# A change to a kernel

A Trainium2 kernel in raw Bass. Each change is traced through the code before it is run; then its result is given, and at the end why.

## The inputs

From the reference program:

~~~python
D_MODEL = 1024
BATCH = 1
SEQ = 256
DEPTH = 2
HEAD_DIM = 64
MOBA_HEADS = D_MODEL // (2 * HEAD_DIM)
NSA_HEADS = D_MODEL // (2 * HEAD_DIM)
NSA_KV_GROUPS = 2
NSA_HPG = NSA_HEADS // NSA_KV_GROUPS
MOBA_BLOCK = 256
MOBA_TOPK = 3
CMP_LEN = 32
CMP_STRIDE = 16
SLC_BLOCK = 64
SLC_TOPN = 16
WINDOW = 512
Q_CHUNK = 128
RMS_EPS = 1e-6
NEG = -1e9
FORCE_BONUS = 1e4
MOBA_W = MOBA_HEADS * HEAD_DIM
NSA_W = NSA_HEADS * HEAD_DIM
KV_W = NSA_KV_GROUPS * HEAD_DIM
SPLITS = [MOBA_W] * 4 + [NSA_W] + [KV_W] * 6 + [3 * NSA_HEADS] + [NSA_W]
D_IN = sum(SPLITS)
GRID_W = 64
NA_HEADS = 16
NA_HEAD_DIM = D_MODEL // NA_HEADS
NA_WIN_H = 8
NA_WIN_W = 16
MLA_HEADS = 16
MLA_Q_LORA = D_MODEL // 4
MLA_KV_LORA = D_MODEL // 8
MLA_NOPE = 64
MLA_ROPE = 32
MLA_V = 64
ROPE_THETA = 10000.0
Q_BLOCK = 128
FFN_DIM = 2816
N_EXPERTS = 8
TOP_K = 2
EXPERT_DIM = 1792
NORM_EPS = 1e-6
_drawn_inputs = setup_inputs
def setup_inputs(seed=0):
    out = dict(first_inputs(seed))
    for name, value in second_inputs(seed + 1).items():
        if name != "x":
            out[name + "_2"] = value
    return out
def setup_inputs(seed=0):
    import zlib
    import numpy as np
    out = dict(_drawn_inputs(seed))
    spreads = {}
    factors = {'pe_k': 8.0,
     'na_rpb_2': 8.0,
     'mla_q_norm_2': 8.0,
     'mla_kv_norm_2': 8.0,
     'final_norm_2': 5.639}
    for name, (base, spread) in spreads.items():
        noise = np.random.default_rng([zlib.crc32(name.encode()), seed]).standard_normal(out[name].shape)
        drawn = base * np.exp(spread * noise) if base else spread * noise
        out[name] = __import__('jax').numpy.asarray(drawn.astype(out[name].dtype))
    for name, factor in factors.items():
        out[name] = (out[name] * factor).astype(out[name].dtype)
    return out
~~~

## The kernel

This version passes the check below. Parts that the changes do not touch are left out, as marked.

~~~python
from contextlib import ExitStack
import numpy as np
import concourse.bass as bass
from concourse import mybir
F32 = mybir.dt.float32
F32R = mybir.dt.float32r
ALU = mybir.AluOpType
ACT = mybir.ActivationFunctionType
AX_X = mybir.AxisListType.X
P = 128
D = 1024
S = 256
MT = S // P
KT = D // P
HD = 64
STEP = 2048
RAW = 6
SPL = 3
EPS = 1e-6
FAR = 1e12
QS = HD ** -0.5
MS = 96 ** -0.5
NEXP = 8
FFN_SLOTS = 11
MOE_SLOTS = 7
MOE_LAG = 3
T_CMP = 15
PHASES = ["pre", "lay0", "lay1", "na", "ffn", "mla", "rt", "go", "moe", "more", "end"]
MORE = 2 * S // (P + 1)
ROUNDS = NEXP + MORE
REPS = {"moe": NEXP, "more": MORE}
KIND = {"lay0": "lay", "lay1": "lay"}
LAY_FEAT = (0, 1, 4, 5)
LAY_PAIRS = 24
LAY_TICKS = LAY_PAIRS + 1
LAY_FILL = [(1, 2) if i % 4 == 3 and i < 16 else (1, 1) for i in range(18)] + [(0, 0)] * (LAY_TICKS - 18)
LAY_ADA = {8: 2, 9: 3, 11: 4, 14: 5}
LAY_OUT = {19: 2, 20: 2, 21: 2, 22: 2}
def lay_steps_before(tick):
    pieces = sum(a + b for a, b in LAY_FILL[:tick])
    out = sum(n for t, n in LAY_OUT.items() if t < tick)
    return 6 + pieces // 4 + (out >= 6) + (out >= 8)
def lay_slots_before(tick):
# ... lines 44 to 55 stand in the diff
    halves = dict(zip((2, 3, 4, 5, 7, 8, 9, 10, 11, 12, 13, 14), (x for j in range(6) for x in ada_steps(j))))
    out = []
    for n in range(20):
        out.append(("w", n))
        if n in halves:
# ... lines 61 to 73 stand in the diff
        out += [("w", n), ("w", n + 1)] + ada_steps(s)
        n += 2
        if s >= 1:
            out.append(("w", n))
            n += 1
    return out + ada_steps(FFN_SLOTS) + [("w", n)]
STEPS = {
    "pre": [x for j in range(6) for x in ada_steps(j)],
    "lay0": layer_steps(),
    "lay1": layer_steps(),
    "na": na_steps(),
    "ffn": ffn_steps(),
    "mla": [("w", i) for i in range(9)],
    "moe": [("w", i) for i in range(3 * MOE_SLOTS)],
    "more": [("w", i) for i in range(3 * MOE_SLOTS)],
}
STEPS = {p: STEPS.get(p, []) for p in PHASES}
SPLITS = {p: sum(x[0] == "w" for x in STEPS[p]) for p in PHASES}
NSTEPS = sum(len(STEPS[p]) * REPS.get(p, 1) for p in PHASES if p != "more")
def ffn_up(s):
    return 0 if s == 0 else 3 * s - 1
def ffn_down(s):
    return 3 * s + 4 if s < FFN_SLOTS - 1 else 3 * FFN_SLOTS - 1
def moe_up(s):
    return 2 * s if s < MOE_LAG else 3 * s - MOE_LAG
def moe_down(s):
    return min(3 * s + 2 * MOE_LAG + 2, 2 * MOE_SLOTS + s)
def ring_plan(size, lengths):
    place, need, start = {}, {}, 0
    owner = [None] * size
    total = 0
    for p in PHASES:
        n, reps = lengths[p], REPS.get(p, 1)
        pad = -n % size if reps > 1 else 0
        place[p] = [(start + i) % size for i in range(n)]
        need[p] = [None] * n
        for _ in range(reps):
            for i in range(n):
                last = owner[place[p][i]]
                if last is not None:
                    k = last + 1 - total
                    need[p][i] = k if need[p][i] is None else max(need[p][i], k)
                owner[place[p][i]] = total + i
            total += n
        start = (start + n + pad) % size
    return place, need
RAW_AT, RAW_NEED = ring_plan(RAW, {p: len(STEPS[p]) for p in PHASES})
SPL_AT, SPL_NEED = ring_plan(SPL, SPLITS)
STEP_OF_SPLIT = {p: [i for i, x in enumerate(STEPS[p]) if x[0] == "w"] for p in PHASES}
COUNTS = {
    "act": {"ffn": 22},
    "act_hi": {"ffn": 22, "moe": 7, "more": 7},
    "act_lo": {"moe": 7, "more": 7},
    "act_tok": {"moe": 7, "more": 7},
    "act_turned": {"moe": 7, "more": 7},
    "ada_sum": {"pre": 6, "lay": 6, "na": 6, "ffn": 12},
    "bank0": {"lay": 5, "na": 3, "ffn": 8},
    "bank1": {"lay": 4, "na": 3, "ffn": 7},
    "bank2": {"lay": 4, "na": 3, "ffn": 7},
    "bank3": {"pre": 6, "lay": 6, "na": 6, "ffn": 12},
    "bank5": {"lay": 1, "na": 1},
    "bank6": {"lay": 1, "na": 1},
    "bank7": {"lay": 1, "na": 1},
    "brow": {"pre": 1, "lay": 1, "na": 1, "ffn": 2},
    "c": {"mla": 2},
    "c_f": {"mla": 1},
    "c_hi": {"mla": 1},
    "c_t": {"mla": 1},
    "cexp": {"lay": 1},
    "chosen": {"rt": 1},
    "ck_in": {"lay": 1},
    "clogits": {"lay": 1},
    "cmp1": {"lay": 1},
    "cmp2": {"lay": 1},
    "cmp_act": {"lay": 1},
    "cmp_kv": {"lay": 3},
    "cmp_tanh": {"lay": 1},
    "cmp_u": {"lay": 1},
    "cn": {"mla": 4},
    "consts": {"pre": 2},
# ... lines 154 to 271 left out
    def at(self, name, k, unit=1):
        v = self.sg.value(name, self.phase, self.rep, k)
        assert not isinstance(v, int) or v > 0, (name, self.phase, k, v)
        return self.sg.sem(name), v * unit
# ... lines 276 to 283 left out
def build(nc, dram):
    ctx = ExitStack()
    with ctx:
        at = [nc.sbuf_base + (-nc.sbuf_base) % 64]
# ... lines 288 to 295 left out
        wh = sb("w_hi", [P, SPL, STEP], F32R)
        wl = sb("w_lo", [P, SPL, STEP], F32R)
# ... lines 298 to 380 left out
        row_no, before, token = rc[:, 0:S], rc[:, S:S + P], rc[:, S + P:S + P + MT]
# ... lines 382 to 444 left out
        def attention_units():
            out = []
            groups = [(b, m) for b in (0, 1) for m in range(2)]
            for gi, (b, m) in enumerate(groups):
                for h in range(8):
                    u = dict(group=gi, branch=b, m=m, col=h, nk=S)
# ... lines 451 to 461 left out
        def na_pairs():
            out = []
            for half in range(2):
                for m in range(MT):
                    for j in range(4):
                        p = 4 * half + j
                        first = 2 * 64 if m == 0 else 0
                        out.append(dict(
# ... lines 470 to 475 left out
        def lay_pairs():
            out = []
            for gi, (b, m) in enumerate([(b, m) for b in ("sel", "win", "moba") for m in range(2)]):
                nk = (m + 1) * P
                tok = slice(m * P, (m + 1) * P)
                for j in range(4):
                    u = dict(group=gi, branch=b, m=m, first=j == 0, nk=nk)
# ... lines 483 to 500 left out
        LAY_BANK = (0, 1, 2, 5, 6, 7) + (0, 1, 2, 0, 1, 2, 0, 1, 2, 0)
        def lay_uses(q):
            return sum(b == LAY_BANK[q] for b in LAY_BANK[:q + 1])
# ... lines 504 to 507 left out
        def uses_to(use):
            return sum(gbank(q) == gbank(use) for q in range(use + 1))
        block = ctx.enter_context(nc.Block())
        @block.sync
        def _(sp):
# ... lines 513 to 551 left out
        def _(pool):
# ... lines 553 to 568 left out
            for name, n in (("x", MT), ("y", 1), ("split_used", SPL)):
                for _ in range(n):
# ... lines 571 to 630 left out
        def _(pe):
# ... lines 632 to 680 left out
            def tok_slot(n, banks, width, first=True, fresh=False):
                for _ in tok_pieces(n, banks, width, first, fresh):
                    pass
            def feat_slot(n, banks, order=(0, 1, 2, 3), fresh=False):
                for _ in feat_pieces(n, banks, order, fresh):
# ... lines 686 to 758 left out
            def layer(l):
# ... lines 760 to 837 left out
                def projections():
                    for s in range(3, 8):
                        b = LAY_BANK[2 * s:2 * s + 2]
                        yield from feat_pieces(2 * s, b) if s in LAY_FEAT else tok_pieces(2 * s, b, 512)
# ... lines 842 to 870 left out
                feat_slot(0, LAY_BANK[0:2], fresh=True)
                feat_slot(2, LAY_BANK[2:4])
                ada(0)
                tok_slot(4, LAY_BANK[4:6], 280)
                ada(1)
                pe.wait_ge(*e.at("lc_in", 0, 16))
                for b in LAY_BANK[1:6]:
                    pe.wait_ge(*e.at(f"bank{b}", 1))
                scores(0)
                fill, out = projections(), out_nsa()
                for i in range(LAY_TICKS):
                    if i == 15:
                        pe.wait_ge(*e.at(f"bank{LAY_BANK[10]}", lay_uses(10)))
                        pe.wait_ge(*e.at(f"bank{LAY_BANK[11]}", lay_uses(11)))
                    if i == 17:
                        pe.wait_ge(*e.at(f"bank{LAY_BANK[12]}", lay_uses(12)))
                        pe.wait_ge(*e.at(f"bank{LAY_BANK[13]}", lay_uses(13)))
# ... lines 888 to 916 left out
                    for _ in range(LAY_FILL[i][0]):
                        next(fill)
                    for _ in range(LAY_OUT.get(i, 0) // 2):
                        next(out)
                    if i < LAY_PAIRS:
                        turn_probs(i)
                    for _ in range(LAY_FILL[i][1]):
                        next(fill)
                    for _ in range(LAY_OUT.get(i, 0) // 2):
                        next(out)
# ... lines 927 to 1028 left out
                    expert()
                count = overfull(pe)
                with pe.Fori(0, MORE) as rep:
                    e.enter("more", rep)
                    with pe.If(count > rep):
                        expert()
                e.enter("end")
                t.matmul(PS[:, 3, 0:1], ident, ones[:, 0:1], start=True, stop=True).then_inc(*e.inc("downs_done"))
            e.enter("pre")
            pe.wait_ge(*e.at("par_in", 1, 16))
            pe.wait_ge(*e.at("consts", 2))
            for j in range(6):
                ada(j)
            for l in range(2):
                layer(l)
            def neighbourhood():
                e.enter("na")
                used.clear()
                def scores(i):
                    u = NAPAIRS[i]
                    if i >= 2:
                        pe.wait_ge(*e.at("logits", 2 * (i - 1)))
                    t.matmul(PS[:, PS_S[i % 2], :].rearrange("p (a k) -> p a k", a=2), u["q"], u["k"],
                             start=True, stop=True).then_inc(*e.inc("scores"))
                def turn_probs(i):
                    pe.wait_ge(*e.at("probs", 2 * (i + 1)))
                    if i >= 1:
                        pe.wait_ge(*e.at("pt", i))
                    for c in range(4):
                        last = t.transpose(PS[:, PS_PT, c * P:(c + 1) * P], lgp[:, i % 3, c * P:(c + 1) * P], ident)
                    last.then_inc(*e.inc("probs_t"))
                def values(i):
                    u = NAPAIRS[i]
                    pe.wait_ge(*e.at("pt", i + 1))
                    if u["first"] and u["group"] >= 1:
                        pe.wait_ge(*e.at("o_used", u["group"]))
                    for a in range(2):
                        h = 2 * (u["pair"] % 4) + a
                        for c in range(2):
                            last = t.matmul(PS[:, PS_O, h * HD:(h + 1) * HD],
                                            ptn[:, i % 2, (2 * a + c) * P:(2 * a + c + 1) * P], u["v"][a][c],
                                            start=c == 0, stop=c == 1)
                    last.then_inc(*e.inc("pv"))
                def turn_o(m, bank):
                    for q in range(4):
                        last = t.transpose(PS[:, bank, q * P:(q + 1) * P], nao[:, m, q * P:(q + 1) * P], ident)
                    last.then_inc(*e.inc("turned"))
                def projections():
                    for s in range(3, 6):
                        b = LAY_BANK[2 * s:2 * s + 2]
                        yield from feat_pieces(2 * s, b) if s < 5 else tok_pieces(2 * s, b, 512)
                def out_first():
                    for m in range(MT):
                        pe.wait_ge(*e.at("h", 5 + m))
                        for c in range(2):
                            w = arrived(12 + c)
                            b = 2 * m + c
                            bank_free(b)
                            for k in range(4):
                                lhs = [a[:, k, m * P:(m + 1) * P] for a in (hh, hl)]
                                last = mm3(PS[:, b, :], lhs, [a[:, k * 512:(k + 1) * 512] for a in w], k == 0, False)
                                if m == 1 and k == 3:
                                    last.then_inc(*e.inc("split_used"))
                                if k % 2 == 1:
                                    yield
                def out_second(m):
                    pe.wait_ge(*e.at("h", 7 + m))
                    for c in range(2):
                        w = arrived(14 + c)
                        for k in range(4):
                            lhs = [a[:, 4 + k, m * P:(m + 1) * P] for a in (hh, hl)]
                            last = mm3(PS[:, 2 * m + c, :], lhs, [a[:, k * 512:(k + 1) * 512] for a in w],
                                       False, k == 3)
                        if m == 1:
                            last.then_inc(*e.inc("split_used"))
                    if m == 0:
                        last.then_inc(*e.inc("out_m0"))
                pe.wait_ge(*e.at("xn", 2))
                turn(xn_n, 0)
                tok_slot(0, LAY_BANK[0:2], 512, fresh=True)
# ... lines 1109 to 1123 stand in the diff
                        scores(i + 1)
                    if i == 8:
                        pe.wait_ge(*e.at("o_used", 1))
                        pe.wait_ge(*e.at("bank3", 4))
                        turn_o(0, 3)
                    if i == 10:
                        pe.wait_ge(*e.at("h", 5))
                    if i in NA_ADA:
                        ada(NA_ADA[i])
                    if i == 11:
                        pe.wait_ge(*e.at("o_used", 2))
                        pe.wait_ge(*e.at("bank3", 5))
                        turn_o(1, 3)
                    if i == 13:
                        pe.wait_ge(*e.at("h", 6))
                    if i == 15:
                        pe.wait_ge(*e.at("o_used", 3))
                        pe.wait_ge(*e.at("logits", 2 * 15))
                        turn_o(0, 4)
                    if i >= 3 and NAPAIRS[i - 2]["first"]:
                        values(i - 2)
                    for _ in range(NA_FILL[i][0]):
                        next(fill)
                    for _ in range(NA_OUT.get(i, 0) // 2):
                        next(out)
                    if i < NA_PAIRS:
                        turn_probs(i)
                    for _ in range(NA_FILL[i][1]):
                        next(fill)
                    for _ in range(NA_OUT.get(i, 0) - NA_OUT.get(i, 0) // 2):
                        if i == 16:
                            pe.wait_ge(*e.at("h", 7))
                        next(out)
                    if i == 1 or i >= 1 and not NAPAIRS[i - 1]["first"]:
                        values(i - 1)
                out_second(0)
                pe.wait_ge(*e.at("o_used", 4))
                turn_o(1, 5)
                out_second(1)
            neighbourhood()
            e.enter("ffn")
            used.clear()
            pe.wait_ge(*e.at("xn", 2))
            turn(xn_f, 0)
            pe.wait_ge(*e.at("h", 4))
            ffn()
            e.enter("mla")
            used.clear()
            pe.wait_ge(*e.at("xn", 2))
            turn(xn_m, 0)
            pe.wait_ge(*e.at("h", 4))
            tok_slot(0, (0, 1), 416, first=False)
            pe.wait_ge(*e.at("cn", 4))
            for k in range(4):
                for m in range(MT):
                    last = t.transpose(PS[:, 4 + k // 2, ((k % 2) * 2 + m) * P:((k % 2) * 2 + m + 1) * P],
                                       cn[:, m, k * P:(k + 1) * P], ident)
            last.then_inc(*e.inc("c_t"))
            pe.wait_ge(*e.at("c", 2))
            for half in range(2):
                w = arrived(2 + half)
                if half == 0:
                    pe.wait_ge(*e.at("down_used", 2))
                for f in range(8):
                    b = 4 * half + f // 2
                    for k in range(2):
                        lhs = [a[:, k * D + f * P:k * D + (f + 1) * P] for a in w]
                        last = mm3(PS[:, b, (f % 2) * S:(f % 2 + 1) * S], lhs, (hh[:, k, :], hl[:, k, :]),
                                   k == 0 and f % 2 == 0, k == 1)
                last.then_inc(*e.inc("split_used"))
            w = arrived(4)
            pe.wait_ge(*e.at("mq", 4))
            for f in range(8):
                lhs = [a[:, f * P:(f + 1) * P] for a in w]
                last = mm3(PS[:, f // 2, (f % 2) * S:(f % 2 + 1) * S], lhs, (hh[:, 2, :], hl[:, 2, :]),
                           f % 2 == 0, True)
            last.then_inc(*e.inc("mk_sum"))
            pe.wait_ge(*e.at("mr", 2))
            for m in range(MT):
                lhs = [a[:, 2, m * P:(m + 1) * P] for a in (hh, hl)]
                for c in range(2):
                    rhs = [a[:, D + c * 512:D + (c + 1) * 512] for a in w]
                    last = mm3(PS[:, 4 + 2 * m + c, :], lhs, rhs, True, True)
            last.then_inc(*e.inc("split_used"))
            pe.wait_ge(*e.at("mkv", 5))
            attention(UNITS)
            pe.wait_ge(*e.at("o_used", 4))
            turn(mo, 1)
            out_proj(5)
            e.enter("rt")
            used.clear()
            pe.wait_ge(*e.at("xn", 2))
            turn(xn_f, 0)
            pe.wait_ge(*e.at("h", 4))
            pe.wait_ge(*e.at("router_lo", 1))
            for kt in range(KT):
                last = mm3(PS[0:NEXP, 0, 0:S], [w[:, kt * NEXP:(kt + 1) * NEXP] for w in (wrh, wrl)],
                           (hh[:, kt, :], hl[:, kt, :]), kt == 0, kt == KT - 1)
# ... lines 1222 to 1229 left out
        def _(act):
# ... lines 1231 to 1233 left out
            def hi_to(n):
                for i in range(done[0], min(n, SPLITS[e.phase])):
                    step = STEP_OF_SPLIT[e.phase][i]
                    r = RAW_AT[e.phase][step]
                    act.wait_ge(*e.at(f"raw_in{r}", sum(q == r for q in RAW_AT[e.phase][:step + 1]), 16))
# ... lines 1239 to 1246 left out
            def squares(xn):
# ... lines 1248 to 1254 left out
                if SPLITS[e.phase]:
                    hi_to(SPL)
# ... lines 1257 to 1321 left out
            def ffn():
                for s in range(FFN_SLOTS):
                    n = ffn_up(s)
                    hi_to(n + 2 + SPL)
# ... lines 1326 to 1338 left out
                    if s >= 1:
# ... lines 1340 to 1342 left out
                        hi_to(ffn_down(s - 1) + 1 + SPL)
# ... lines 1344 to 1366 left out
            def expert(block):
# ... lines 1368 to 1374 left out
                for s in range(MOE_SLOTS):
                    n = moe_up(s)
                    hi_to(n + 1 + SPL)
                    summed(n)
                    a.activation(hb[:, s % 2, :], PS[:, s % 2, 0:S], ACT.Tanh, scale=0.5).then_inc(*e.inc("tanh"))
                    hi_to(n + 2 + SPL)
# ... lines 1381 to 1420 left out
            def layer(l):
# ... lines 1422 to 1429 left out
                def scaled_q(s, dst, table):
                    act.wait_ge(*e.at("lc_in", 0, 16))
                    for f in range(4):
                        b = LAY_BANK[2 * s + f // 2]
# ... lines 1434 to 1437 left out
                def out_rows(s, dst):
                    for m in range(MT):
                        b = LAY_BANK[2 * s + m]
                        a.activation(dst[:, m, :], PS[:, b, 0:dst.shape[2]], ACT.Copy).then_inc(*e.inc(f"bank{b}"))
                def slot(s):
                    summed(2 * s)
                    if s == 0:
                        if l == 0:
                            act.wait_ge(*e.at("zeros", 0))
                        b = LAY_BANK[1]
# ... lines 1448 to 1457 left out
                    if s == 5:
                        for i in range(2):
                            b = LAY_BANK[2 * s + i]
# ... lines 1461 to 1467 left out
                    if s in (3, 7):
# ... lines 1469 to 1471 left out
                        for m in range(MT):
                            a.activation(z[:, m, :], PS[:, LAY_BANK[2 * s + m], :], ACT.Tanh,
# ... lines 1474 to 1502 left out
                for m in range(MT):
                    act.wait_ge(*e.at(f"bank{LAY_BANK[4 + m]}", 1))
# ... lines 1505 to 1508 left out
                for i in range(LAY_TICKS):
# ... lines 1510 to 1539 left out
                    hi_to(lay_steps_before(i) + SPL)
# ... lines 1541 to 1552 left out
            def neighbourhood():
# ... lines 1554 to 1559 left out
                def slot(s):
                    summed(2 * s)
                    if s in (1, 3):
                        for i in range(2):
                            b = LAY_BANK[2 * s + i]
# ... lines 1565 to 1567 left out
                    elif s in (2, 4):
                        act.wait_ge(*e.at("zeros_na", s // 2))
                        for i in range(2):
                            b = LAY_BANK[2 * s + i]
# ... lines 1572 to 1577 left out
                    else:
                        c = 0 if s == 0 else 512
                        for m in range(MT):
                            b = LAY_BANK[2 * s + m]
# ... lines 1582 to 1608 left out
                for i in range(NA_TICKS):
# ... lines 1610 to 1613 left out
                    for s in range(max(na_steps_before(i) // 2, 3), na_steps_before(i + 1) // 2):
                        slot(s)
                    if i in NA_ADA:
                        ada_out(NA_ADA[i], 0)
# ... lines 1618 to 1627 left out
                    hi_to(min(na_steps_before(i) + SPL, 14) if i < 13 else 15)
# ... lines 1629 to 1684 left out
        def _(dve):
# ... lines 1686 to 1692 left out
            def raw_to(n):
                ph = e.phase
                for i in range(done[0], min(n, len(STEPS[ph]))):
                    step, r = STEPS[ph][i], RAW_AT[ph][i]
                    if step[0] == "w":
                        s = SPL_AT[ph][step[1]]
                        dve.wait_ge(*e.at("hi", step[1] + 1))
                        v.tensor_tensor(wl[:, s, :], raw[:, r, :], wh[:, s, :].bitcast(F32),
                                        ALU.subtract).then_inc(*e.inc("raw_used"))
                        dve.wait_ge(*e.last("raw_used"))
                    elif step[0] == "ada":
                        _, j, kh = step
                        dve.wait_ge(*e.at(f"raw_in{r}", sum(q == r for q in RAW_AT[ph][:i + 1]), 16))
                        dst = acc[:, j % 2, :]
                        if kh == 0:
                            if j >= 2:
                                dve.wait_ge(*e.at("ada_sum", j - 1))
                        c = cs[:, 0 if ph in ("pre", "lay0") else 1, :]
                        for k in range(4):
                            kt = kh * 4 + k
                            w = raw[:, r, k * 512:(k + 1) * 512]
                            if kt == 0:
                                ins = v.tensor_scalar(dst, w, c[:, kt:kt + 1], None, ALU.mult)
                            else:
                                ins = v.scalar_tensor_tensor(out=dst, in0=w, scalar=c[:, kt:kt + 1], in1=dst,
                                                             op0=ALU.mult, op1=ALU.add)
                            if k < 3:
                                link(ins)
                            else:
                                ins.then_inc(*e.inc("raw_used"))
                                dve.wait_ge(*e.last("raw_used"))
                    done[0] = i + 1
            def split_to(n):
                ph = e.phase
                n = min(n, SPLITS[ph])
                raw_to(STEP_OF_SPLIT[ph][n - 1] + 1)
# ... lines 1729 to 1826 left out
            def ffn():
                for s in range(FFN_SLOTS):
                    n = ffn_up(s)
                    split_to(n + 2 + SPL)
# ... lines 1831 to 1847 left out
                    if s >= 1:
                        split_to(ffn_down(s - 1) + 1 + SPL)
                raw_to(999)
# ... lines 1851 to 1862 left out
            def expert():
# ... lines 1864 to 1868 left out
                for s in range(MOE_SLOTS):
                    n = moe_up(s)
                    split_to(n + 1 + SPL)
# ... lines 1872 to 1878 left out
                    split_to(n + 2 + SPL)
# ... lines 1880 to 1882 left out
                split_to(SPLITS[e.phase])
# ... lines 1884 to 1967 left out
            raw_to(99)
            def layer(l):
# ... lines 1970 to 1972 left out
                split_to(1)
# ... lines 1974 to 2087 left out
                def z_gate(s):
                    z = zn if s == 3 else zm
                    for m in range(MT):
                        b = LAY_BANK[2 * s + m]
# ... lines 2092 to 2101 left out
                split_to(5)
                dve.wait_ge(*e.at("split_used", 2))
                b = LAY_BANK[0]
# ... lines 2105 to 2117 left out
                split_to(9)
# ... lines 2119 to 2123 left out
                for i in range(LAY_TICKS):
# ... lines 2125 to 2136 left out
                        cmp_logits()
                    if i == 4:
                        cmp_probs()
                    if i == 5:
                        cmp_pt()
                    if i == 6:
                        cmp_y(0)
                    if i == 7:
                        cmp_y(1)
                    if i == 18:
                        lo_part(1, 1, 0, 3)
                    if i == 19:
                        lo_part(2, 1, 1, 1)
                    if i == 23:
                        lo_part(3, 0, 0, 4)
                    split_to(lay_steps_before(i) + SPL)
                finish(5)
                lo_part(4, 0, 1, 5)
                raw_to(999)
                for m in range(MT):
                    if m == 0:
                        dve.wait_ge(*e.at("out_m0", 1))
                    else:
                        dve.wait_ge(*e.at("split_used", 20))
                    dve.wait_ge(*e.at("sq", 3 + m))
                    b = PS_OUT[m]
                    link(v.tensor_tensor(scaled_y[:, m, :], PS[:, b:b + 2, :].rearrange("p a b -> p (a b)"),
                                         gate[0][:], ALU.mult))
                    dve.wait_ge(*e.at("rstd", 2 + m))
                    v.scalar_tensor_tensor(out=x[:, m, :], in0=scaled_y[:, m, :],
                                           scalar=st[:, s_rs + 2 + m:s_rs + 3 + m], in1=x[:, m, :],
                                           op0=ALU.mult, op1=ALU.add).then_inc(*e.inc("x"))
                    dve.wait_ge(*e.last("x"))
            for l in range(2):
                layer(l)
            def neighbourhood():
                start("na")
                split_to(1)
                make_ab(1, pcol("bcol", 0, 16))
                norm(xn_n, ab[:, 0, :], ab[:, 1, :])
                def logits(i):
                    u = NAPAIRS[i]
                    dve.wait_ge(*e.at("scores", i + 1))
                    dve.wait_ge(*e.at(f"rp_in{u['pair'] % 4}", u["half"] + 1, 16))
                    if i >= 3:
                        dve.wait_ge(*e.at("probs_t", i - 2))
                    dve.sem_inc(settled)
                    for k in range(2):
                        c = u["group"] * 8 + 2 * (u["pair"] % 4) + k
                        v.tensor_tensor_reduce(lgp[:, i % 3, k * S:(k + 1) * S], u["bias"][k],
                                               PS[:, PS_S[i % 2], k * S:(k + 1) * S], -1.0, 3e38,
                                               ALU.add, ALU.min, mn(c)).then_inc(*e.inc("logits"))
                        dve.wait_ge(*e.last("logits"))
                def finish(g):
                    u = NAPAIRS[4 * g]
                    dve.wait_ge(*e.at("probs", 8 * g + 8))
                    link(v.reciprocal(rinv(0, 8), st[:, 96 + 8 * g:104 + 8 * g]))
                    dve.wait_ge(*e.at("pv", 4 * g + 4))
                    if g >= 2:
                        dve.wait_ge(*e.at("turned", 3 + g))
                    o = PS[:, PS_O, :].rearrange("p (h d) -> p h d", h=8)
                    v.tensor_tensor(nao[:, u["m"], :].rearrange("p (h d) -> p h d", h=8), o, bc(rinv(0, 8)),
                                    ALU.mult).then_inc(*e.inc("o_used"))
                    dve.wait_ge(*e.last("o_used"))
                def lo_part(n, half, m, bank):
                    dve.wait_ge(*e.at("h_hi", 4 + n))
                    cols = (slice(None), slice(4 * half, 4 * half + 4), slice(m * P, (m + 1) * P))
                    v.tensor_tensor(hl[cols], PS[:, bank, :].rearrange("p (k s) -> p k s", k=4),
                                    hh[cols].bitcast(F32), ALU.subtract).then_inc(*e.inc("h"))
                    dve.wait_ge(*e.last("h"))
                split_to(9)
                logits(0)
                for i in range(NA_TICKS):
                    if i + 1 < NA_PAIRS:
                        logits(i + 1)
                    if i >= 5 and i % 4 == 1:
                        finish((i - 5) // 4)
                    if i == 8:
                        lo_part(1, 0, 0, 3)
                    if i == 11:
# ... lines 2217 to 2228 stand in the diff
                for m in range(MT):
                    if m == 0:
                        dve.wait_ge(*e.at("out_m0", 1))
                    else:
                        dve.wait_ge(*e.at("split_used", 16))
                    link(v.tensor_tensor(scaled_y[:, m, :], PS[:, 2 * m:2 * m + 2, :].rearrange("p a b -> p (a b)"),
                                         gate[1][:], ALU.mult))
                    v.tensor_tensor(x[:, m, :], x[:, m, :], scaled_y[:, m, :], ALU.add).then_inc(*e.inc("x"))
                    dve.wait_ge(*e.last("x"))
            neighbourhood()
            def finish_plain(dst):
                def finish(u, o, ri):
                    m, b = u["m"], u["branch"]
                    v.tensor_tensor(dst[:, m, b * 512:(b + 1) * 512].rearrange("p (h d) -> p h d", h=8),
                                    o, bc(ri), ALU.mult).then_inc(*e.inc("o_used"))
                    dve.wait_ge(*e.last("o_used"))
                return finish
            start("ffn")
            split_to(1)
            make_ab(0, pcol("bcol", 16, 32))
            norm(xn_f, ab[:, 0, :], ab[:, 1, :])
            ffn()
            update_x(gate[0], (SPLITS["ffn"], SPLITS["ffn"]))
            start("mla")
            split_to(1)
            make_ab(1, pcol("bcol", 32, 48))
            norm(xn_m, ab[:, 0, :], ab[:, 1, :])
            split_to(3)
            dve.wait_ge(*e.at("rstd", 2))
            dve.wait_ge(*e.at("down_used", 2))
            kt4 = hb[:, 3, 0:128]
            for m in range(MT):
                v.tensor_scalar(cn[:, m, 0:256], dsb[:, m, 0:256], st[:, s_rs + 2 + m:s_rs + 3 + m], None,
                                ALU.mult).then_inc(*e.inc("cn"))
                dve.wait_ge(*e.last("cn"))
                link(v.tensor_scalar(cn[:, m, 256:384], dsb[:, m, 256:384], st[:, s_rs + 4 + m:s_rs + 5 + m], None,
                                     ALU.mult))
                x1, x2 = dsb[:, m, 384:400], dsb[:, m, 400:416]
                cc, ss = pcol("kcos", m * 16, m * 16 + 16), pcol("ksin", m * 16, m * 16 + 16)
                q = [kt4[:, i * 16:(i + 1) * 16] for i in range(4)]
                for dst, p0, p1 in ((q[0], x1, cc), (q[1], x2, ss), (q[2], x1, ss), (q[3], x2, cc)):
                    link(v.tensor_tensor(dst, p0, p1, ALU.mult))
                k0 = cn[:, m, 384:512].rearrange("p (r i) -> p r i", r=4)
                link(v.tensor_tensor(k0[:, :, 0:16], q[0].unsqueeze(1).broadcast_to([P, 4, 16]),
                                     q[1].unsqueeze(1).broadcast_to([P, 4, 16]), ALU.subtract))
                v.tensor_tensor(k0[:, :, 16:32], q[2].unsqueeze(1).broadcast_to([P, 4, 16]),
                                q[3].unsqueeze(1).broadcast_to([P, 4, 16]), ALU.add).then_inc(*e.inc("cn"))
                dve.wait_ge(*e.last("cn"))
            dve.wait_ge(*e.at("c_t", 1))
            for k in range(3):
                ins = v.tensor_scalar(hb[:, k, :], PS[:, 4 + k // 2, (k % 2) * S:(k % 2 + 1) * S],
                                      pcol("lnorm", k, k + 1), None, ALU.mult)
                if k < 2:
                    link(ins)
            ins.then_inc(*e.inc("c_f"))
            dve.wait_ge(*e.last("c_f"))
            v.tensor_copy(kr[:], PS[:, 5, S:2 * S]).then_inc(*e.inc("c"))
            dve.wait_ge(*e.last("c"))
            dve.wait_ge(*e.at("c_hi", 1))
            v.tensor_tensor(hl[:, 0:3, :], hb[:, 0:3, :], hh[:, 0:3, :].bitcast(F32),
                            ALU.subtract).then_inc(*e.inc("c"))
            dve.wait_ge(*e.last("c"))
            split_to(5)
            dve.wait_ge(*e.at("split_used", 4))
            dve.wait_ge(*e.at("mc", 1, 16))
            tab = lambda i: mc[:, i * S:(i + 1) * S].unsqueeze(1).broadcast_to([P, 4, S])
            link(v.tensor_tensor(mt2[:], PS[:, 6:8, :].rearrange("p a b -> p (a b)").rearrange("p (k s) -> p k s", s=S),
                                 tab(2), ALU.mult))
            v.tensor_tensor(mr[:], PS[:, 4:6, :].rearrange("p a b -> p (a b)").rearrange("p (k s) -> p k s", s=S),
                            tab(1), ALU.mult).then_inc(*e.inc("mr"))
            dve.wait_ge(*e.last("mr"))
            v.tensor_tensor(mr[:], mr[:], mt2[:], ALU.add).then_inc(*e.inc("mr"))
            dve.wait_ge(*e.last("mr"))
            dve.wait_ge(*e.at("split_used", 5))
            v.tensor_copy(mv[:].rearrange("p m d -> p (m d)"),
                          PS[:, 4:8, :].rearrange("p a b -> p (a b)")).then_inc(*e.inc("mkv"))
            split_to(8)
            attention(UNITS, finish_plain(mo))
            h_lo_psum()
            raw_to(999)
# ... lines 2309 to 2411 left out
def kernel(**inputs):
# ... lines 2413 to 2426 left out
    def halves(w):
        return [ktiles(w[:512]), ktiles(w[512:])]
    def emit(phase, splits, ada):
        for step in STEPS[phase]:
            if step[0] == "w":
                put(splits[step[1]])
            else:
                u, j = divmod(step[1], 6)
                put(halves(ada[u][:, j * 512:(j + 1) * 512])[step[2]])
# ... lines 2436 to 2441 left out
    def mlp_blocks(gu, down, slots, lag):
# ... lines 2443 to 2445 left out
        out = list(halves(ups[0]))
        for s in range(1, slots):
            out += halves(ups[s])
# ... lines 2449 to 2454 left out
    for l in range(2):
# ... lines 2456 to 2461 left out
        blocks = [b for s in slots for b in halves(s)]
        out = [halves(a["w_out"][l][:, c:c + 512]) for c in (0, 512)]
# ... lines 2464 to 2468 left out
    out = [halves(wo[:, c:c + 512]) for c in (0, 512)]
    emit("na", [b for s in slots for b in halves(s)] + [out[c][half] for half in range(2) for c in range(2)], [units[3]])
# ... lines 2471 to 2477 left out
    emit("mla", halves(down) + [
# ... lines 2479 to 2482 left out
    ] + halves(wo[:, 0:512]) + halves(wo[:, 512:1024]), [])
# ... lines 2484 to 2532 left out
~~~

## The check

Each version is built for the chip and then run in the instruction-level simulator with its race detector on. The run must end, and the outputs must be finite and agree with the reference within bounds. A version can fail by a data race, a semaphore race, a deadlock, NaN or inf, wrong values, a read of memory that it has not written, or a refusal by the build. The simulator fills memory that was never written with NaN and refuses most reads of bytes that still belong to an earlier tile. The race detector takes semaphore waits and drains, with what follows from them, as order. Queue order serves between TensorE's matmuls and transposes, except in the row-tile case below; on another engine it does not order a compute instruction's write after an earlier compute instruction's read, whatever the distance. It also counts as data races, when nothing orders them, two engines on one PSUM bank and 32-partition quadrant, reads included; two matmuls from different row tiles of one tiling mode into one bank and quadrant; and two Pool instructions in which different Q7 cores both read or both write the same 16 partitions, the cores being counted from each operand's start partition. A wait on an engine's compute instruction covers its earlier compute instructions. Most reads of SBUF or PSUM bytes last written under another tensor's name are refused, padding included.

## Change 1, to the kernel above

~~~diff
--- before.py
+++ after.py
@@ -44,12 +44,12 @@
     return min(lay_steps_before(tick), 16) // 2
 NA_PAIRS = 16
 NA_TICKS = NA_PAIRS + 1
-NA_FILL = [(1, 2)] * 8 + [(0, 0)] * (NA_TICKS - 8)
+NA_AHEAD = 2
+NA_FILL = [(1, 2), (1, 1), (1, 1), (1, 2), (1, 1), (1, 1)] + [(1, 1)] * 4 + [(0, 0)] * (NA_TICKS - 10)
 NA_OUT = {10: 1, 11: 1, 12: 1, 13: 1, 14: 1, 15: 1, 16: 2}
-NA_ADA = {1: 1, 4: 2, 7: 3, 10: 4, 13: 5}
-NA_RAW = {8: 23, 9: 24, 10: 25, 11: 26, 12: 26}
+NA_ADA = {1: 1, 4: 2, 7: 3, 9: 4, 12: 5}
 def na_steps_before(tick):
-    return 6 + sum(a + b for a, b in NA_FILL[:tick]) // 4
+    return 6 + (NA_AHEAD + sum(a + b for a, b in NA_FILL[:tick])) // 4
 def ada_steps(j):
     return [("ada", j, 0), ("ada", j, 1)]
 def layer_steps():
@@ -61,13 +61,13 @@
             out.append(halves[n])
     return out
 def na_steps():
-    halves = dict(zip((2, 4, 5, 7, 8, 9, 10, 11), (x for j in range(4) for x in ada_steps(j))))
+    halves = dict(zip(range(2, 14), (x for j in range(6) for x in ada_steps(j))))
     out = []
-    for n in range(14):
+    for n in range(16):
         out.append(("w", n))
         if n in halves:
             out.append(halves[n])
-    return out + ada_steps(4) + ada_steps(5) + [("w", 14), ("w", 15)]
+    return out
 def ffn_steps():
     out, n = [], 0
     for s in range(FFN_SLOTS):
@@ -1109,15 +1109,17 @@
                 feat_slot(2, LAY_BANK[2:4])
                 feat_slot(4, LAY_BANK[4:6])
                 ada(0)
-                for b in LAY_BANK[0:6]:
+                fill, out = projections(), out_first()
+                for _ in range(NA_AHEAD):
+                    next(fill)
+                for b in LAY_BANK[1:6]:
                     pe.wait_ge(*e.at(f"bank{b}", 1))
                 scores(0)
-                fill, out = projections(), out_first()
                 for i in range(NA_TICKS):
                     if i == 7:
                         for q in (6, 7, 8, 9):
                             pe.wait_ge(*e.at(f"bank{LAY_BANK[q]}", lay_uses(q)))
-                    if i == 9:
+                    if i == 10:
                         for q in (10, 11):
                             pe.wait_ge(*e.at(f"bank{LAY_BANK[q]}", lay_uses(q)))
                     if i + 1 < NA_PAIRS:
@@ -2217,12 +2219,7 @@
                         lo_part(2, 0, 1, 3)
                     if i == 15:
                         lo_part(3, 1, 0, 4)
-                    if i < 8:
-                        split_to(min(na_steps_before(i) + SPL, 14))
-                    elif i < 13:
-                        raw_to(NA_RAW[i])
-                    else:
-                        split_to(15)
+                    split_to(min(na_steps_before(i) + SPL, 14) if i < 13 else 15)
                 finish(3)
                 raw_to(999)
                 lo_part(4, 1, 1, 5)
~~~

### Trace

1. The hunks, in the diff's order.
   - `NA_FILL` is respread with `NA_AHEAD = 2`. `NA_ADA` moves ada(4) from tick 10 to 9 and ada(5) from 13 to 12. `NA_RAW` goes, and `na_steps_before` counts the two early pieces. Touched: projection pieces, bank 3 and raw timing.
   - `na_steps` places all twelve ada halves after w2 to w13 and drops the tail. Touched: the raw ring order.
   - PE draws two fill pieces before `scores(0)`. The bank wait shrinks from `LAY_BANK[0:6]` to `[1:6]`, and the wait for q 10 and 11 moves from tick 9 to 10.
   - DVE's three-way raw/split choice becomes a single `split_to(min(...,14) if i < 13 else 15)`.

2. Piece totals. The old fill was 8 × 3 = 24. The new one is 2 + 3+2+2+3+2+2 + 4×2 = 24, which is three slots of 8 pieces. Pieces before ticks 0 to 10 are 2, 5, 7, 9, 12, 14, 16, 18, 20, 22, 24. `na_steps_before` gives 6, 7, 7, 8, 9, 9, 10, 10, 11, 11, 12. The step list has 16 w and 12 ada, 28 as before (14+8+4+2). `emit` and `ring_plan` both read `STEPS`, so placement and data stay in agreement.

3. New step indices: for n from 2 to 14, w(n) is step 2n−2. So w8 is 14, w12 is 22, a5.0 is 23, w13 is 24, a5.1 is 25, w14 is 26 and w15 is 27. Likewise a2.0 is 11 and a4.1 is 21.

4. Does `split_to(9)` before `logits(0)` hang, now that it includes a2.0? DVE waits there for `e.at("ada_sum", 1)`, which is PE's ada(0), issued after slots 0, 2 and 4. Those need w0 to w5, all at steps ≤ 8, and ada(0) needs a0.1 at step 5. All precede step 11 on DVE. Raw step 14 reuses the slot of step 8, also earlier. This closes.

5. Is bank 0 unguarded for the two early pieces? `out_first` prints `bank_free(b)` before its first write. The layer path also waits only `LAY_BANK[1:6]` before its fill, whose first bank is `LAY_BANK[6]` = 0, so the generator carries that wait there. The body of `feat_pieces` is left out. Nothing printed shows a failure here.

6. Does the delayed q 10/11 wait leave v of the second half unprotected? Slot 5 supplies it, and its 24th piece falls in tick 9. The first reader is `values(8)`. Pair 8 is `first`, so it runs under `values(i - 2)` at i = 10, after the moved wait. At i = 9, pair 7 is not first and pair 8 is, so neither call fires. This closes on `if i == 10`.

7. Middle splits. At tick 1 DVE calls `split_to(10)` and a3.0 waits ada_sum 2; PE's ada(1) comes at tick 1, right after `scores(2)`. At tick 4 a4.0 waits ada_sum 3; ada(2) follows `scores(5)` in tick 4. w9, w10, w11 and w12 need w6, w7, w8 and w9 used, which happens at ticks 0, 2, 3 and 5. Each comes in time. ACT's slot 3 falls at its tick 2 and slot 4 at tick 5. Piece 16 now comes after `turn_probs(5)`, but the old piece 8 likewise came after `turn_probs(2)`, with slot 3 at tick 2. So ACT must already give the probabilities before its slot. This closes.

8. Bank 3 at ticks 8 to 10. `COUNTS` gives `bank3` six in na, equal to `ada_sum`, so each ada takes bank 3 and is evacuated once. At tick 8 PE waits `e.at("bank3", 4)`, which is ada 0 to 3, then runs `turn_o(0, 3)`, which transposes into bank 3. DVE at tick 8 runs `lo_part(1, 0, 0, 3)`, reading `PS[:, bank, :]` and raising h to 5. PE waits for that with `if i == 10: pe.wait_ge(*e.at("h", 5))`, placed ahead of `if i in NA_ADA`. The old ada(4) at tick 10 came behind this wait; the new one at tick 9 comes before it.

9. Does another wait order ada(4) behind the read?
   - `scores(10)` at tick 9 waits logits 18, which is `logits(8)`, done at DVE tick 7, before the tick 8 `lo_part`.
   - ada(4)'s own accumulator finishes with a4.1, step 21, within `split_to(13)` at DVE tick 6.
   - The bank3 evacuation count for ada(3) was already waited on at tick 8.
   - `turn_probs(8)` and `values(7)` wait on `probs` and `pt`. The printed DVE loop of this phase produces neither.
   - Fill pieces 21 and 22 use w11, split at DVE tick 4, and tick 9's fills follow ada(4).

   So nothing listed here orders PE's matmul into bank 3 behind DVE's read of the same bank and quadrants. The Trainium skill's PSUM page states that TensorE writing while VectorE reads one bank and quadrant is a collision, with no arbitration by the hardware. The body of `ada` is left out; the printed lines give it no wait on `h`.

10. The same again for ada(5). `turn_o(1, 3)` is at tick 11, `lo_part(2, 0, 1, 3)` at DVE tick 11, and the h 6 wait is at `if i == 13`. ada(5) now issues at tick 12, ahead of it.

11. Can ada(5) start at tick 12 at all? It sums an accumulator completed by a5.1, step 25. For i < 13 DVE goes at most to `split_to(14)`, that is `raw_to(25)`, steps 0 to 24. Step 25 comes only with `split_to(15)` at tick 13, after `logits(14)`, which waits scores 15. `scores(14)` is issued by PE at tick 13, behind ada(5). The old code reached step 25 through `raw_to(26)` at tick 11. This is a cycle: PE waits for a5.1, DVE for `scores(14)`.

12. Weighing. There are two faults: ada(4)'s write to bank 3 at tick 9, ahead of the `h` 5 wait, and the cycle at tick 12. Neither depends on the schedule. The bank 3 accesses at ticks 8 and 9 happen before either engine reaches the cycle, so the race detector should meet them first. A stop at tick 12 would be the outcome if the race were only reported after a completed run. The forecast is a data race on PSUM bank 3.

Verdict before the run: it fails with a data race (chance of passing: 3 in 100).

### Result

The version deadlocked.

~~~text
DeadlockException: Deadlock detected!
simulate(): machine quiescent with 5 timeline(s) still parked — deadlock:
  Core 0: PE waits for DVE, DVE waits for PE.
  The program has branches, so an instruction said to be still to come may never run.
  Core 0: PE is stuck at I-4090 (EventSemaphore, just before kernel.py:698): raw_used (Sem108) is 101 and must be >= 102. DVE I-10703 (TensorScalarPtr, kernel.py:1719) would add 1, but comes 14 instructions after I-10683, where DVE is stuck; 110 more instructions would add to it.
  Core 0: DVE is stuck at I-10683 (EventSemaphore, just before kernel.py:2188): scores (Sem144) is 62 and must be >= 63. PE I-4113 (Matmult, kernel.py:1051) would add 1, but comes 19 instructions after I-4090, where PE is stuck; 33 more instructions would add to it.
  Core 0: ACT is stuck at I-8135 (EventSemaphore, just before kernel.py:1597): probs_t (Sem150) is 60 and must be >= 61. PE I-4098 (Matmult, kernel.py:1058) would add 1, but comes 7 instructions after I-4090, where PE is stuck; 35 more instructions would add to it.
  Core 0: PL is stuck at I-974 (EventSemaphore, just before kernel.py:562): sq (Sem119) is 10 and must be >= 12. ACT I-8172 (Activation, kernel.py:1255) would add 1, but comes 23 instructions after I-8135, where ACT is stuck; 11 more instructions would add to it.
  Core 0: SP is stuck at I-347 (DMACopy, kernel.py:520): raw_used (Sem108) is 101 and must be >= 102. DVE I-10703 (TensorScalarPtr, kernel.py:1719) would add 1, but comes 14 instructions after I-10683, where DVE is stuck; 110 more instructions would add to it.
~~~

## Trying a fix

Step 11 found it. PE lacks raw_used 102 for ada(5); DVE's stop at scores 63, 48 layer counts plus 15, is `logits(14)`. `12: 5` set it off. A repair must place ada(5) behind `scores(14)`; entries 10 and 13 also restore steps 9 and 10's `h` waits.

~~~diff
--- before.py
+++ after.py
@@ -48,5 +48,5 @@
 NA_FILL = [(1, 2), (1, 1), (1, 1), (1, 2), (1, 1), (1, 1)] + [(1, 1)] * 4 + [(0, 0)] * (NA_TICKS - 10)
 NA_OUT = {10: 1, 11: 1, 12: 1, 13: 1, 14: 1, 15: 1, 16: 2}
-NA_ADA = {1: 1, 4: 2, 7: 3, 9: 4, 12: 5}
+NA_ADA = {1: 1, 4: 2, 7: 3, 10: 4, 13: 5}
 def na_steps_before(tick):
     return 6 + (NA_AHEAD + sum(a + b for a, b in NA_FILL[:tick])) // 4
~~~

At tick 13 PE issues `scores(14)` before ada(5), so DVE can pass `logits(14)` and sum a5.1 in `split_to(15)`. DVE's `finish(2)` needs only `pv` 12 from tick 12. The `h` waits at 10 and 13 again precede both bank 3 writes. The fills at ticks 8 and 9 likely read only k tiles 4 to 7, which `lo_part(1, 0, 0, 3)` spares. Left-out ACT waits and the early pieces remain the risk; a pass is likely. Chance of passing: 87 in 100.

The patched version passed the check.

The run confirms that the cycle is gone; it was not run on a chip. Restoring `10: 4, 13: 5` cures it, giving up the earlier ticks for `ada(4)` and `ada(5)`. `10: 4` was not tested alone. From the printed order, `raw_to(26)` at DVE tick 11 would also break the cycle, but leave step 9's hazard; so placing `ada(5)` behind `scores(14)` is one repair, not one that a repair "must" make.

"Again precede both bank 3 writes" is false, and so is the claim that entry 13 restores an `h` wait: `ada(5)` comes before `if i == 13:` and its `h` 6 wait, as it did in the old kernel. "Needs only `pv` 12 from tick 12" leaves out that `finish(2)` also waits `probs` 24 and `turned` 5. The k tiles rest on left-out lines.

## Why change 1 failed

The deciding rule comes from the code: each engine takes its stream in order, and here each waits for an increment queued behind the other's wait. Before the change `raw_to(26)` made a5.1 at DVE tick 11, and `ada(5)` came behind `scores(14)`. A chip would hang too; the Trainium skill's page on debugging hangs names unsatisfiable semaphore waits as a cause.

The trace in hindsight. Step 11 found the cycle exactly; step 12 went wrong by ranking it second: "the race detector should meet them first". That took the bank 3 accesses of step 9 to be unordered, but ACT's `hi_part(1, 0, 0, 3)` waits for `split_used` 12, which PE raises with the 24th piece, behind `ada(4)`, and DVE's `lo_part(1, 0, 0, 3)` waits for `h_hi` 5 from that `hi_part`. Both claims rested partly on the unprinted body of `ada`: the cycle on its wait for a5.1, which the message confirms as the `raw_used` wait, and the supposed race on its having no wait that covers the read.

Step 10 is false. In the failing version a5.1 follows `lo_part(2, 0, 1, 3)` in DVE's order, so the `raw_used` wait before `ada(5)` would cover that read.

In the old kernel `ada(4)` at tick 10 came behind the `h` 5 wait, and `NA_RAW` ran a4.1 at tick 9 and a5.1 at tick 11, each after its `lo_part`; for `ada(5)`, which came ahead of the `h` 6 wait, that order was the protection. In the patched version `ada(4)` follows the `h` 5 wait again. `ada(5)` still comes ahead of the `h` 6 wait, but a5.1 comes at DVE tick 13, after the tick 11 `lo_part`, so its `raw_used` wait covers the read.

To carry over. When a consumer moves to an earlier tick, find the tick at which the other engine's schedule makes its last input, and list the waits ahead of it there. A cycle that the waits force should not be ranked below a race whose two accesses the other engines' waits may still order.
